# A change to a kernel

A Trainium2 kernel in raw Bass. Each change is traced through the code before it is run; then its result is given, and at the end why.

## The inputs

From the reference program:

~~~python
D_MODEL = 2048
BATCH = 1
SEQ = 256
DEPTH = 1
N_MIXERS = 2
N_META = 16
CONV_WIDTH = 31
HEAD_DIM = 64
N_HEADS = D_MODEL // HEAD_DIM
N_KV_HEADS = N_HEADS // 8
GROUP = N_HEADS // N_KV_HEADS
WINDOW = 128
BLOCK = 128
N_BUCKETS = 32
MAX_DISTANCE = 128
D_FF = ((8 * D_MODEL + 3 * 256 - 1) // (3 * 256)) * 256
QKV_WIDTH = (N_HEADS + 2 * N_KV_HEADS) * HEAD_DIM
RMS_EPS = 1e-6
LN_EPS = 1e-5
NEG_INF = -1e30
CHUNK = 64
CONV_WIDTH_2 = 1024
CONV_K = 3
SGU_WIDTH = 1024
SGU_HEADS = 8
SGU_HEAD_DIM = SGU_WIDTH // SGU_HEADS
SGU_BLOCK = 128
N_BRANCH = 2
IN_COLS = 3 * CONV_WIDTH_2 + 2 * SGU_WIDTH + N_BRANCH * D_MODEL
N_GROUPS = 4
EXPERTS_PER_GROUP = 4
N_EXPERTS = N_GROUPS * EXPERTS_PER_GROUP
TOP_K_INNER = 2
D_EXPERT = D_MODEL // 4
EPS = 1e-6
_drawn_inputs = setup_inputs
def setup_inputs(seed=0):
    out = dict(first_inputs(seed))
    for name, value in second_inputs(seed + 1).items():
        if name != "x":
            out[name + "_2"] = value
    return out
def setup_inputs(seed=0):
    import zlib
    import numpy as np
    out = dict(_drawn_inputs(seed))
    spreads = {}
    factors = {'norm_ffn_post': 3.191,
     'norm_mix_g_2': 3.529,
     'sgu_ln_g_2': 8.0,
     'sgu_ln_b_2': 29.941,
     'sgu_b_s_2': 6.987,
     'norm_ffn_g_2': 4.716,
     'b_router_group_2': 4.571,
     'b_router_expert_2': 64.0,
     'norm_final_g_2': 7.892}
    for name, (base, spread) in spreads.items():
        noise = np.random.default_rng([zlib.crc32(name.encode()), seed]).standard_normal(out[name].shape)
        drawn = base * np.exp(spread * noise) if base else spread * noise
        out[name] = jnp.asarray(drawn.astype(out[name].dtype))
    for name, factor in factors.items():
        out[name] = (out[name] * factor).astype(out[name].dtype)
    return out
~~~

## The kernel

This version passes the check below. Parts that the changes do not touch are left out, as marked.

~~~python
from contextlib import ExitStack, contextmanager
import concourse.bass as bass
from concourse import mybir
ALU = mybir.AluOpType
ACT = mybir.ActivationFunctionType
AX_X = mybir.AxisListType.X
F32 = mybir.dt.float32
F32R = mybir.dt.float32r
BF16 = mybir.dt.bfloat16
I32 = mybir.dt.int32
P = 128
PANEL = 2048
RING = 4
BANK = 512
ds = bass.ds
class Tally:
    def __init__(self, sem):
        self.sem, self.base, self.k = sem, 0, 0
    def mark(self, instruction):
        instruction.then_inc(self.sem, 1)
        self.k += 1
    def wait(self, eng, back=0):
        eng.wait_ge(self.sem, self.base + (self.k - back))
@contextmanager
def rounds(eng, count, *counted):
    before = [t.k for t, _ in counted]
# ... lines 27 to 41 left out
):
    D = x.shape[2]
    T = x.shape[1]
# ... lines 45 to 47 left out
    TOK = T // P
    NC = D // BANK
# ... lines 50 to 54 left out
    CW = conv_w_2.shape[2]
    CT = CW // P
    SW = sgu_ln_g_2.shape[1]
# ... lines 58 to 60 left out
    GROUPS = w_router_group_2.shape[2]
    EXPERTS = w_exp_gate_2.shape[1]
    PER = EXPERTS // GROUPS
    DE = w_exp_gate_2.shape[3]
    ET = DE // P
# ... lines 66 to 69 left out
    A = 0
    B = A + 2 * KT
# ... lines 72 to 79 left out
    G = UP + 2 * CT
    MOE = G + KT
    JOB = 3 * PER * ET
# ... lines 83 to 88 left out
    with ctx:
# ... lines 90 to 92 left out
        def sem(name):
            return ctx.enter_context(nc.semaphore(name))
# ... lines 95 to 99 left out
        raw = sb("raw", [P, RING, PANEL])
        whi = sb("whi", [P, 2, PANEL], F32R)
        wlo = sb("wlo", [P, 2, PANEL], F32R)
        xT = sb("xT", [P, KT * 2 * TM], F32R)
        h = sb("h", [P, TOK, D])
        tmp = sb("tmp", [P, TOK, D])
        gB = sb("gB", [P, D])
# ... lines 107 to 114 left out
        st = sb("st", [P, 96])
# ... lines 116 to 118 left out
        ps = ctx.enter_context(nc.psum_tensor("ps", [P, 8, BANK], F32))
# ... lines 120 to 130 left out
        UT = 2 * KT
# ... lines 132 to 148 left out
        hT, hT_last = (moe_r[:, hT_at + b * 2 * ET * P:hT_at + (b + 1) * 2 * ET * P].rearrange("p (o k c) -> p o k c", o=2, k=ET)
                       for b in range(2))
        iota = moe_f[:, 0:P]
        tok_rows = tmp[:, 0, :]
# ... lines 153 to 155 left out
        V_DW = P
# ... lines 157 to 159 left out
        SSQ, SS, RT, RS, MV, BN, SLOTW = 0, 8, 12, 16, 20, 24, 48
# ... lines 161 to 164 left out
        hi_ready = sem("hi_ready")
        lo_pool = sem("lo_pool")
        lo_ready = sem("lo_ready")
        mm_done = sem("mm_done")
# ... lines 169 to 174 left out
        gain_in = sem("gain_in")
# ... lines 176 to 181 left out
        ssq_ready = sem("ssq_ready")
# ... lines 183 to 185 left out
        xn_ready = sem("xn_ready")
# ... lines 187 to 244 left out
        rows_ready = sem("rows_ready")
        rows_turned = sem("rows_turned")
        xg_hi = sem("xg_hi")
        xg_lo = sem("xg_lo")
        sig_g = sem("sig_g")
        gsl_ready = sem("gsl_ready")
        hid_e = sem("hid_e")
# ... lines 252 to 263 stand in the diff
        w_exp_g = w_exp_gate_2.rearrange("l e d f -> (l e d) f")
        w_exp_u = w_exp_up_2.rearrange("l e d f -> (l e d) f")
        w_exp_d = w_exp_down_2.rearrange("l e f d -> (l e f) d")
        block = ctx.enter_context(nc.Block())
        @block.sync
        def _(sp):
            def panel(n, s, src, rows, first=False):
                slot = s % RING
                if not first:
                    if isinstance(n, int) and n + s - RING < B:
                        sp.wait_ge(lo_pool, n + s - RING + 1)
                    else:
                        sp.wait_ge(lo_ready, n + (s - RING - B + 1))
                dst = raw[:, slot, :].rearrange("p (k c) -> p k c", c=rows)
                sp.dma_start(dst, src).then_inc(raw_in[slot], 16)
            def columns(w, c, width=P):
                return w[:, ds(c, width)].rearrange("(k p) n -> p k n", p=P)
            def rows_of(w, r):
                return w[ds(r, P), :].rearrange("(a p) n -> p a n", p=P)
            for t in range(TOK):
                sp.dma_start(h[:, t, :], x[0, t * P:(t + 1) * P, :]).then_inc(x_in[t], 16)
            for src, at in ((norm_mix_pre, V_PRE), (conv_b_in, V_BIN), (conv_b_dw, V_BDW), (conv_ln_g, V_LG),
                            (conv_ln_b, V_LB), (norm_ffn_pre, V_FPRE), (norm_mix_g_2, V_MIX2)):
                r = src.rearrange("a (k p) -> (a k) p", p=P)
                sp.dma_start(vst[at:at + r.shape[0], 0, :], r).then_inc(vec_in, 16)
            taps = conv_w_dw[0].rearrange("t (k p) -> (t k) p", p=P)
            for q in range(4):
                r = min(P, TAPS * KT - q * P)
                sp.dma_start(vst[0:r, 1 + q, :], taps[q * P:q * P + r, :]).then_inc(vec_in, 16)
            sp.dma_start(vst[0:3 * CT, 5, :], conv_w_2[0].rearrange("t (k p) -> (t k) p", p=P)).then_inc(vec_in, 16)
# ... lines 294 to 297 left out
            with sp.Fori(1, B // 4) as r:
                n = r * 4
                for s in range(4):
                    m, g = divmod(s, 2)
                    slot = s
                    sp.wait_ge(lo_pool, n + (s - RING + 1))
                    dst = raw[:, slot, :].rearrange("p (k c) -> p k c", c=P)
                    sp.dma_start(dst, columns(w_in, n * (P // 2) + (g * D + m * P))).then_inc(raw_in[slot], 16)
# ... lines 306 to 320 left out
            with sp.Fori(0, (8) // 4) as r:
                j = r * 4
                for s in range(4):
                    src = w_in_2[0, ds((j + s) * (2 * P), 2 * P), 3 * CW + SW:3 * CW + 2 * SW]
                    panel(j + ZV, s, src.rearrange("(k p) n -> p k n", p=P), SW)
            with sp.Fori(0, (2 * CT) // 4) as r:
                j = r * 4
                for s in range(4):
                    m, g = divmod(s, 2)
                    panel(j + CH, s, columns(w_in_2[0], j * (P // 2) + (m * P + (1 + g) * CW)), P)
            for first, col, count in ((BG, 0, CT), (U, 3 * CW, CT), (GT, 3 * CW + 2 * SW, 2 * KT)):
                with sp.Fori(0, (count) // 4) as r:
                    j = r * 4
                    for s in range(4):
                        panel(j + first, s, columns(w_in_2[0], (j + s) * P + col), P)
            with sp.Fori(0, (2 * CT) // 4) as r:
                j = r * 4
                for s in range(4):
                    m, g = divmod(s, 2)
                    w = (w_up_conv_2, w_up_sgu_2)[g][0]
                    panel(j + UP, s, columns(w, j * P + m * 2 * P, 2 * P), 2 * P)
            with sp.Fori(0, (KT) // 4) as r:
                j = r * 4
                for s in range(4):
# ... lines 345 to 352 stand in the diff
            def job(n, e0):
                expert_in(w_exp_g, n, 0, e0)
                expert_in(w_exp_u, n, 4, e0)
                with sp.Fori(0, PER - 1) as e:
                    expert_in(w_exp_g, n + e * 12, 8, e0 + e + 1)
                    expert_in(w_exp_u, n + e * 12, 12, e0 + e + 1)
                    expert_down(n + e * 12, 16, e0 + e)
                expert_down(n, JOB - 4, e0 + (PER - 1))
            with sp.Fori(0, GROUPS) as g:
                job(g * JOB + MOE, g * PER)
            sp.wait_ge(jobs_ready, 1)
            extra = nc.sync.value_load(sti[0:1, 0:1], min_val=GROUPS, max_val=GROUPS + 1)
            over = nc.sync.value_load(sti[0:1, 1:2], min_val=0, max_val=GROUPS - 1)
# ... lines 366 to 374 stand in the diff
            own.mark(pool.memset(ident[:, :], 0.0))
            pool.memset(ones[:, :], 1.0).then_inc(ones_ready, 1)
            pool.memset(zrow[:, :], 0.0).then_inc(ones_ready, 1)
            own.wait(pool)
            pool.affine_select(out=ident[:, :], in_=ident[:, :], compare_op=ALU.not_equal, fill=1.0, base=0,
                               pattern=[[-1, P]], channel_multiplier=1).then_inc(ident_ready, 1)
            pool.wait_ge(ssq_ready, 3)
            pool.memset(uext[:, :, 0:PAD], 0.0).then_inc(pad_ready, 1)
            with pool.Fori(0, KT // 2) as r:
                n = r * 4
                for s in range(4):
                    pool.wait_ge(hi_ready, n + (s + 1))
                    pool.tensor_tensor(wlo[:, s % 2, :], raw[:, s, :], whi[:, s % 2, :], ALU.subtract).then_inc(lo_pool, 1)
# ... lines 388 to 392 left out
            pool.dma_start(gB[0:1, :], conv_b_out).then_inc(gain_in, 16)
            pool.wait_ge(open_done, 1)
            pool.dma_start(gB[:, :], norm_mix_post.to_broadcast([P, D])).then_inc(gain_in, 16)
            pool.wait_ge(post_done, 8)
            pool.dma_start(gB[:, :], norm_ffn_post.to_broadcast([P, D])).then_inc(gain_in, 16)
            pool.wait_ge(post_done, 16)
            pool.dma_start(gB[:, 0:SW], sgu_ln_g_2.to_broadcast([P, SW])).then_inc(gain_in, 16)
            pool.dma_start(gB[:, SW:2 * SW], sgu_ln_b_2.to_broadcast([P, SW])).then_inc(gain_in, 16)
            pool.wait_ge(gain_in, 80)
            for t in range(TOK):
                pool.wait_ge(v_norm, t + 1)
                own.mark(pool.tensor_tensor(vbuf[:, t, :], vbuf[:, t, :], gB[:, 0:SW], ALU.mult))
                own.wait(pool)
                pool.tensor_tensor(vbuf[:, t, :], vbuf[:, t, :], gB[:, SW:2 * SW], ALU.add).then_inc(v_ready, 1)
            pool.wait_ge(v_ready, 2)
            pool.dma_start(gB[:, :], norm_ffn_g_2.to_broadcast([P, D])).then_inc(gain_in, 16)
# ... lines 409 to 414 left out
            pool.dma_start(gB[:, :], norm_final_g_2.rearrange("(a d) -> a d", a=1).to_broadcast([P, D])).then_inc(gain_in, 16)
            pool.wait_ge(spat_done, 1)
            own.mark(pool.memset(wsT[:, 0, :], 1.0))
            own.wait(pool)
            pool.affine_select(out=wsT[:, 0, :], in_=wsT[:, 0, :], compare_op=ALU.is_gt, fill=0.0, base=0,
                               pattern=[[1, P]], channel_multiplier=-1).then_inc(tri_ready, 1)
# ... lines 421 to 426 stand in the diff
            fn = nc.scalar.activation
            def hi(n, s):
                if not (isinstance(n, int) and n + s < 2):
                    a.wait_ge(mm_done, n + (s - 1))
                a.wait_ge(raw_in[s % RING], n * 4 + (16 * (s // RING) + 16))
                fn(whi[:, s % 2, :], raw[:, s % RING, :], ACT.Copy).then_inc(hi_ready, 1)
            def root(src, dst, scale, eps):
                fn(dst, src, ACT.Sqrt, bias=eps, scale=scale).then_inc(root_ready, 1)
            def warm(q):
                fn(st[:, WARM + q:WARM + q + 1], st[:, EPS_AT:EPS_AT + 1], ACT.Sqrt)
            def squares(src, t, rows_in=P):
                fn(tiles[0:rows_in, 8 * t:8 * t + 8, :].rearrange("p k c -> p (k c)"), src, ACT.Square,
                   accum_out=st[0:rows_in, SS + t:SS + t + 1]).then_inc(ssq_ready, 1)
            a.dma_start(gB[0:META, :], meta_tokens).then_inc(meta_in, 16)
            a.wait_ge(var_ready, 3)
            warm(2)
# ... lines 443 to 445 left out
            squares(gB[0:META, :], 2, META)
            a.wait_ge(x_in[1], 16)
            squares(h[:, 1, :], 1)
            a.wait_ge(ssq_ready, 3)
            root(st[:, SS:SS + 3], st[:, RT:RT + 3], 1.0 / D, st[:, EPS_AT:EPS_AT + 1])
            a.wait_ge(scale_ready, 1)
            fn(tmp[:, 0, :], h[:, 0, :], ACT.Copy, scale=st[:, RS:RS + 1]).then_inc(xn_ready, 1)
# ... lines 453 to 458 left out
            for k in range(KT):
                a.wait_ge(turned, k + 1)
                fn(xTA[:, k, 0:TM], ps[:, k % 4, 0:TM], ACT.Copy,
                   scale=vcol[:, V_PRE + k:V_PRE + k + 1]).then_inc(xhi_ready, 1)
            hi(0, 1)
            def a_group(g):
                for s in range(4):
# ... lines 466 to 469 left out
                    if s % 2:
                        fn(sgA[:, m, :], ps[:, 4 + s, 0:TM], ACT.Sigmoid,
                           bias=vcol[:, ds(g * 2 + (V_BIN + KT + m), 1)]).then_inc(sig_a, 1)
            def diagonals(g, count):
                a.wait_ge(pe_taps, g * 2 + 2)
                for m in range(2):
                    for q in range(count):
                        tap = TAPS - count + q
                        fn(diag[:, m * KT + q, :], ident[:, :], ACT.Copy,
                           scale=vcol[:, ds(g * 2 + (V_DW + tap * KT + m), 1)]).then_inc(diag_ready, 1)
# ... lines 480 to 485 left out
            for q in range(4):
                a.wait_ge(cent, q + 1)
                fn(tmp[:, q // 2, (q % 2) * 4 * T:(q % 2 + 1) * 4 * T],
                   cv[:, 4 * q:4 * q + 4, :].rearrange("p k c -> p (k c)"), ACT.Square).then_inc(sq_done, 1)
            a.wait_ge(ws_turned, 1)
            for b in range(2):
                fn(wsT[:, 4 * b:4 * b + 4, :].rearrange("p h i -> p (h i)"), ps[:, 2 + b, :], ACT.Copy).then_inc(ws_ready, 1)
            a.wait_ge(sums_done, 2)
            root(ps[:, 0, T:2 * T], rstdb, 1.0 / D, st[:, LN_EPS_AT:LN_EPS_AT + 1])
            def silu_tile(j, s):
                a.wait_ge(z_ready, j + (s + 1))
                a.wait_ge(u_ready, j + (s - 1 + 2))
                fn(sg[:, s % 2, :], xs[:, s % 2, :], ACT.Sigmoid).then_inc(zs_ready, 1)
            def split_act(src, step, s, panel, ready=None):
                if ready is not None:
                    a.wait_ge(ready[0], ready[1])
                if panel is not None:
                    a.wait_ge(mm_done, panel - 1)
                fn(act[:, s % 2, 0, :], src, ACT.Copy).then_inc(act_hi, 1)
# ... lines 505 to 526 left out
            def post(q, n):
                warm(q)
                for t in range(TOK):
                    if t == 0:
                        a.wait_ge(tok_done, q + 1)
                    else:
                        a.wait_ge(mm_done, n)
                    for c in range(NC):
                        b = t * NC + c
                        if b >= 3:
                            a.wait_ge(ssq_ready, 3 + 10 * q + b - 2)
                        fn(wk[:, (b % 3) * BANK:(b % 3 + 1) * BANK], ps[:, b, :], ACT.Square,
                           accum_out=st[:, SSQ + b:SSQ + b + 1]).then_inc(ssq_ready, 1)
# ... lines 540 to 552 left out
            def turn(count, gain, bank):
                for k in range(KT):
                    a.wait_ge(turned, KT * count + k + 1 + (k + 1) % 2)
                    b = bank + k // 2 % 4
                    fn(xT5[:, k, 0:T], ps[:, b, k % 2 * T:k % 2 * T + T], ACT.Copy,
                       scale=vcol[:, gain + k:gain + k + 1]).then_inc(xhi_ready, 1)
            post(0, C)
            turn(1, V_FPRE, 0)
            def half(f, s, bank):
                a.wait_ge(feat_free, f + (s + 4 - 1))
                fn(t1[:, s % 2, :], ps[:, bank, T:2 * T], ACT.Copy).then_inc(feat_half, 1)
            with a.Fori(0, FT // 2) as g:
                for s in range(4):
                    a.wait_ge(mm_done, g * 4 + (C + s + 1))
                    half(g * 4 + F_C, s, 4 + s)
                    hi(g * 4 + C, s + 2)
                    if s % 2:
                        a.wait_ge(feat_free, g * 4 + (F_C + s + 4))
                        a.wait_ge(hid_ready, g * 2 + (s // 2 + 2 - 1))
                        fn(sg[:, s // 2, :], xs[:, s // 2, :], ACT.Sigmoid).then_inc(sig_c, 1)
# ... lines 573 to 590 left out
            for b in range(4):
                fn(vscr[:, b * BANK:(b + 1) * BANK], ps[:, b, :], ACT.Square).then_inc(vsq, 1)
            for b in range(4):
                a.wait_ge(varg, b + 1)
                fn(vscr[:, b * BANK:(b + 1) * BANK], vscr[:, b * BANK:(b + 1) * BANK], ACT.Sigmoid).then_inc(vsig, 1)
            hi(CH, 2)
            for t in range(TOK):
                a.wait_ge(var_ready, 7 + t + 1)
                fn(st[:, RT + t:RT + t + 1], st[:, MV + 2 * t + 1:MV + 2 * t + 2], ACT.Sqrt, bias=st[:, EPS_AT:EPS_AT + 1]).then_inc(root_ready, 1)
            def halves(n0, f0, j, first=False):
                for s in range(4):
                    a.wait_ge(mm_done, j + (n0 + s + 1))
# ... lines 603 to 610 left out
            with a.Fori(0, (CT) // 4) as r:
                j = r * 4
                for s in range(4):
                    f = F_E + U - CH
                    a.wait_ge(mm_done, j + (U + s + 1))
# ... lines 616 to 618 left out
                    fn(sg[:, s % 2, :], xs[:, s % 2, :], ACT.Square).then_inc(usq, 1)
                    a.wait_ge(uarg, j + (s + 1))
                    fn(sg[:, s % 2, :], sg[:, s % 2, :], ACT.Sigmoid).then_inc(usig, 1)
            a.sem_inc(gate_ready, 2)
            def gt_group(j, last=False):
                for s in range(4):
                    f = F_E + GT - CH
                    a.wait_ge(mm_done, j + (GT + s + 1))
# ... lines 627 to 630 left out
                    fn(tile_of(tiles, j, s), xs[:, s % 2, :], ACT.Sigmoid).then_inc(gate_ready, 1)
# ... lines 632 to 634 left out
            a.wait_ge(mm_done, UP)
            for q in range(4):
                src = yc if q < 2 else tiles[:, UT:UT + CT, :]
# ... lines 638 to 640 left out
                fn(xT5[:, 4 * q:4 * q + 4, 0:T], src[:, k:k + 4, :], ACT.Copy).then_inc(pair_hi, 1)
                if q == 1:
                    hi(UP, 1)
            with a.Fori(0, (2 * CT) // 4) as r:
                j = r * 4
                for s in range(4):
                    a.wait_ge(mm_done, j + (UP + s + 1))
# ... lines 648 to 650 left out
            for s in range(2):
                a.wait_ge(fused_done, 1)
                fn(act[:, s, 0, :], tiles[:, s, :], ACT.Copy).then_inc(act_hi, 1)
# ... lines 654 to 662 left out
            warm(4)
            pre(23, 24)
            for t in range(TOK):
                a.wait_ge(xn_ready, 7 + t + 1)
                fn(tH[:, t, :], tmp[:, t, :], ACT.Copy).then_inc(thi_ready, 1)
            for q in range(8):
                a.wait_ge(tt_turned, q + 1)
                fn(tiles[:, 2 * q:2 * q + 2, :].rearrange("p k c -> p (k c)"), ps[:, q, :], ACT.Copy).then_inc(tt_ready, 1)
            a.wait_ge(r_shift, 1)
# ... lines 672 to 686 stand in the diff
            gathered(0, 0)
            for q in range(4):
                if q < 3:
                    gathered(0, q + 1)
                gathered_hi(0, q)
            a.wait_ge(r_shift, 2)
            fn(st[:, 80:88], st[:, 72:80], ACT.Exp).then_inc(r_exp, 1)
            a.wait_ge(jobs_ready, 1)
            jobs = nc.scalar.value_load(sti[0:1, 0:1], min_val=GROUPS, max_val=GROUPS + 1)
            with a.Fori(0, jobs) as jb:
                n = jb * JOB + MOE
                hi(n, 0)
                hi(n, 1)
                result_hi()
# ... lines 701 to 706 left out
                fn(SelT, ps[:, 3, 0:2 * P].rearrange("p (t c) -> p t c", t=TOK), ACT.Copy).then_inc(selT_ready, 1)
                fn(st[:, SLOTW:SLOTW + PER], ps[:, 3, 2 * P:2 * P + PER], ACT.Copy).then_inc(selT_ready, 1)
                def gate_up(n, s0, turn_at):
# ... lines 710 to 714 left out
                    hi(n, s0 + 7)
# ... lines 716 to 719 left out
                gate_up(n, JOB - 16, jb * PER + PER - 1)
                hi(n, JOB - 8)
                gathered(jb * 4 + 4, 0)
                hi(n, JOB - 7)
                gathered(jb * 4 + 4, 1)
                hi(n, JOB - 6)
                gathered_hi(jb * 4 + 4, 0)
                gathered(jb * 4 + 4, 2)
                hi(n, JOB - 5)
                turned_hi(jb * PER + PER, hT_last)
                gathered_hi(jb * 4 + 4, 1)
                hi(n, JOB - 4)
                gathered(jb * 4 + 4, 3)
                gathered_hi(jb * 4 + 4, 2)
                hi(n, JOB - 3)
# ... lines 735 to 747 stand in the diff
            V = nc.vector
            def lo(n, s):
                v.wait_ge(hi_ready, n + (s + 1))
                V.tensor_tensor(wlo[:, s % 2, :], raw[:, s % RING, :], whi[:, s % 2, :], ALU.subtract).then_inc(lo_ready, 1)
            def flat(x3):
                return x3.rearrange("p k c -> p (k c)")
            def tile_of(t, j, s):
                if isinstance(j, int):
                    return t[:, j + s, :]
                return t[:, ds(j + s, 1), :].rearrange("p a c -> p (a c)")
            V.memset(st[:, 0:EPS_AT], 0.0).then_inc(var_ready, 1)
            V.memset(st[:, EPS_AT:EPS_AT + 1], RMS_EPS).then_inc(var_ready, 1)
            V.memset(st[:, LN_EPS_AT:LN_EPS_AT + 1], LN_EPS).then_inc(var_ready, 1)
# ... lines 761 to 765 left out
            V.reciprocal(st[:, RS:RS + 3], st[:, RT:RT + 3]).then_inc(scale_ready, 1)
            v.wait_ge(scale_ready, 1)
            V.tensor_scalar(tmp[:, 1, :], h[:, 1, :], st[:, RS + 1:RS + 2], None, ALU.mult).then_inc(xn_ready, 1)
            V.tensor_scalar(gB[0:META, :], gB[0:META, :], st[0:META, RS + 2:RS + 3], None, ALU.mult).then_inc(xn_ready, 1)
# ... lines 770 to 774 left out
            v.sem_inc(glu_done, 2)
            v.wait_ge(pad_ready, 1)
            def glu(g, m):
                v.wait_ge(sig_a, g * 2 + (m + 1))
                V.scalar_tensor_tensor(out=uext[:, ds(g * 2 + m, 1), PAD:EXT].rearrange("p a c -> p (a c)"),
                                       in0=ps[:, 4 + 2 * m, 0:TM], scalar=vcol[:, ds(g * 2 + (V_BIN + m), 1)],
                                       in1=sgA[:, m, :], op0=ALU.add, op1=ALU.mult).then_inc(glu_done, 1)
            def conv_pair(g, taken, last=False):
                dsts = [cv[:, ds(g * 2 + m, 1), :].rearrange("p a c -> p (a c)") for m in range(2)]
                accs = [ps[:, 1, m * T:(m + 1) * T] for m in range(2)]
                for tap in range(TAPS - taken):
                    if tap == TAPS // 2 and not last:
                        glu(g + 1, 0)
                    for m in range(2):
                        src = uext[:, ds(g * 2 + m, 1), tap:tap + T].rearrange("p a c -> p (a c)")
# ... lines 790 to 793 left out
                        else:
                            own.wait(v, 1)
# ... lines 796 to 798 left out
                own.wait(v)
                for m in range(2):
                    v.wait_ge(pe_taps, g * 2 + (m + 1 + 2))
                    V.tensor_tensor(dsts[m], dsts[m], ps[:, 2 + m, 0:T], ALU.add).then_inc(conv_done, 1)
# ... lines 803 to 811 left out
            own.wait(v)
# ... lines 813 to 819 left out
            own.wait(v)
            v.sem_inc(u_ready, 2)
            def norm_tile(j, s):
# ... lines 823 to 826 left out
                own.wait(v)
                gcol = vcol[:, ds(j + (V_LG + s), 1)]
                bcol = vcol[:, ds(j + (V_LB + s), 1)]
                V.tensor_scalar(t, t, gcol, bcol, ALU.mult, ALU.add).then_inc(z_ready, 1)
# ... lines 831 to 834 left out
            def split_act(src, s, count):
                v.wait_ge(act_hi, count)
                V.tensor_tensor(act[:, s % 2, 1, :], src, act[:, s % 2, 0, :], ALU.subtract).then_inc(act_lo, 1)
# ... lines 838 to 857 left out
            def post(q, gain, n):
                v.wait_ge(gain_in, gain)
# ... lines 860 to 1025 left out
            for q in range(4):
                src = yc if q < 2 else tiles[:, UT:UT + CT, :]
# ... lines 1028 to 1063 left out
            for t in range(TOK):
# ... lines 1065 to 1068 left out
                for c in range(NC):
                    hc = h[:, t, c * BANK:(c + 1) * BANK]
# ... lines 1071 to 1076 left out
            at = [0]
# ... lines 1078 to 1179 left out
            def result_lo(count, chunks=range(NC)):
                for c in chunks:
                    v.wait_ge(y_hi, count + (c + 1))
                    V.tensor_tensor(yh[:, 1, c * BANK:(c + 1) * BANK], ps[:, 4 + c, :], yh[:, 0, c * BANK:(c + 1) * BANK],
                                    ALU.subtract).then_inc(y_lo, 1)
            def take(t, count, chunks=range(NC), bank=4):
                for c in chunks:
                    v.wait_ge(scat_done, count + (NC * t + c + 1))
                    hc = h[:, t, c * BANK:(c + 1) * BANK]
                    V.tensor_tensor(hc, hc, ps[:, bank + c, :], ALU.add).then_inc(add_done, 1)
# ... lines 1190 to 1192 left out
            def hidden(n, last, weight, count):
                v.wait_ge(mm_done, n + last)
# ... lines 1195 to 1205 left out
            jobs = nc.vector.value_load(sti[0:1, 0:1], min_val=GROUPS, max_val=GROUPS + 1)
            with v.Fori(0, jobs) as jb:
# ... lines 1208 to 1244 left out
                gate_up(n, JOB - 16, jb * PER + PER, jb * PER + PER - 1)
                lo(n, JOB - 8)
                hidden(n, JOB - 8, SLOTW + PER - 1, jb * PER + PER)
                lo(n, JOB - 7)
                lo(n, JOB - 6)
                gathered_lo(jb * 4 + 4, 0)
                lo(n, JOB - 5)
                turned_lo(jb * PER + PER, hT_last)
                gathered_lo(jb * 4 + 4, 1)
                lo(n, JOB - 4)
                gathered_lo(jb * 4 + 4, 2)
                lo(n, JOB - 3)
# ... lines 1257 to 1272 stand in the diff
            tr = nc.tensor.transpose
            pe.wait_ge(ident_ready, 1)
            pe.wait_ge(ones_ready, 2)
            pe.wait_ge(vec_in, 16 * 12)
            for r in range(6):
# ... lines 1278 to 1280 left out
            def a_hi_products(k, slot, bank):
                w = whi[:, slot, k * P:(k + 1) * P]
                mm(ps[:, bank, 0:TM], w, xTA[:, k, 0:TM], start=(k == 0), stop=False)
                mm(ps[:, bank, 0:TM], w, xTA[:, k, TM:2 * TM], start=False, stop=False)
            pe.sem_inc(pe_taps, 2)
            pe.wait_ge(xn_ready, 3)
            pe.wait_ge(vec_ready, 1)
            pe.wait_ge(hi_ready, 1)
# ... lines 1289 to 1304 left out
            def a_group(g, first=False, sums=True):
                for s in range(4):
                    bank = 4 + s
                    if not first:
                        pe.wait_ge(glu_done, g * 2 + (s // 2 - 2 + 1 + 2))
                    if not (first and s == 0):
                        pe.wait_ge(hi_ready, g * 4 + (s + 1))
# ... lines 1312 to 1317 left out
                    i.then_inc(mm_done, 1)
# ... lines 1319 to 1322 left out
            def conv_taps(g, back, count):
# ... lines 1324 to 1326 left out
                for m in range(2):
                    for q in range(count):
                        tap = TAPS - count + q
                        pe.wait_ge(diag_ready, g * (2 * PE_TAPS) + (2 * back * PE_TAPS + m * count + q + 1))
                        src = uext[:, ds(g * 2 + (2 * back + m), 1), tap:tap + T].rearrange("p a c -> p (a c)")
                        i = mm(ps[:, 2 + m, 0:T], diag[:, m * KT + q, :], src, start=(q == 0), stop=(q == count - 1))
                    i.then_inc(pe_taps, 1)
            def conv_sums(g, at):
                pe.wait_ge(conv_done, g * 2 + (at + 2))
                for m in range(2):
                    src = cv[:, ds(g * 2 + (at + m), 1), :].rearrange("p a c -> p (a c)")
# ... lines 1338 to 1351 left out
            for q in range(4):
                pe.wait_ge(sq_done, q + 1)
                for k in range(4):
                    at = (q % 2) * 4 * T + k * T
                    i = mm(ps[:, 0, T:2 * T], ones[:, :], tmp[:, q // 2, at:at + T], start=False, stop=True, skip_group_check=True)
            i.then_inc(sums_done, 1)
            pe.wait_ge(gain_in, 16)
# ... lines 1359 to 1364 left out
            def row_panel(n, s, step):
                pe.wait_ge(hi_ready, n + (s + 1))
# ... lines 1367 to 1376 left out
                pe.wait_ge(lo_ready, n + (s + 1 - B))
                all_banks(0, wlo).then_inc(mm_done, 1)
            def last_row_panel(n, s, step):
                pe.wait_ge(hi_ready, n + (s + 1))
                pe.wait_ge(act_hi, step)
                pe.wait_ge(act_lo, step)
                for t in range(TOK):
                    for part, w in ((0, whi), (1, whi), (0, wlo)):
                        if w is wlo:
                            pe.wait_ge(lo_ready, n + (s + 1 - B))
# ... lines 1387 to 1401 left out
            def turn(count, bank):
                pe.wait_ge(xn_ready, 3 + 2 * count)
                for q in range(KT // 2):
                    if q >= 4:
                        pe.wait_ge(xlo_ready, KT * count + 2 * (q - 3))
                    for k in range(2):
                        for t in range(TOK):
                            at = (2 * q + k) * P
                            i = tr(ps[:, bank + q % 4, k * T + t * P:k * T + (t + 1) * P], tmp[:, t, at:at + P], ident[:, :])
                    i.then_inc(turned, 2)
            def feature_panel(n, s, f, bank, k0=0, count=KT, part=0, width=P, arrival=None):
# ... lines 1413 to 1415 left out
                for k in range(count):
                    at = k * width + part * P
# ... lines 1418 to 1422 left out
                for k in range(count):
                    at = k * width + part * P
# ... lines 1425 to 1444 left out
            for q in range(8):
# ... lines 1446 to 1453 left out
                pe.wait_ge(hi_ready, ZV + q + 1)
# ... lines 1455 to 1457 left out
                pe.wait_ge(lo_ready, ZV + q + 1 - B)
                banks(0, wlo).then_inc(mm_done, 1)
# ... lines 1460 to 1464 left out
            for hd in range(HEADS):
                for t in range(TOK):
                    at = (hd % 2) * T + t * P
# ... lines 1468 to 1471 left out
            def up_group(j, arrival=None):
                for s in range(4):
# ... lines 1474 to 1477 left out
                    i.then_inc(mm_done, 1)
# ... lines 1479 to 1510 left out
            mm(ps[:, 1, 8:12], ones[:, :], ohg[:, 4:8], start=False, stop=True).then_inc(rank_done, 1)
            pe.wait_ge(tlo_ready, 2)
            gates = wk[:, GATE:GATE + 8]
            def gather(count, q):
                if not (isinstance(count, int) and count + q == 0):
                    pe.wait_ge(rows_ready, count + q)
# ... lines 1517 to 1521 left out
            def turn_rows(count, q):
                pe.wait_ge(rows_ready, count + (q + 1))
# ... lines 1524 to 1528 left out
            def in_panel(n, s, q, bank):
                pe.wait_ge(hi_ready, n + (s + 1))
                for o in range(2):
                    for k in range(4):
                        mm(ps[:, bank, :], xg[:, o, 4 * q + k, :], whi[:, s % 2, k * DE:(k + 1) * DE],
                           start=(q == 0 and o == 0 and k == 0), stop=False)
                pe.wait_ge(lo_ready, n + (s + 1 - B))
                for k in range(4):
                    i = mm(ps[:, bank, :], xg[:, 0, 4 * q + k, :], wlo[:, s % 2, k * DE:(k + 1) * DE],
                           start=False, stop=(q == 3 and k == 3))
                i.then_inc(mm_done, 1)
            def expert_in(n, s0, bank):
                for q in range(4):
                    in_panel(n, s0 + q, q, bank)
            def down_panel(n, s, r, src):
                def banks(o, w):
                    for c in range(NC):
                        i = mm(ps[:, 4 + c, :], src[:, o, r, :], w[:, s % 2, c * BANK:(c + 1) * BANK],
                               start=False, stop=True, skip_group_check=True)
                    return i
                pe.wait_ge(hi_ready, n + (s + 1))
                banks(0, whi)
# ... lines 1551 to 1566 stand in the diff
            def scatter_second(jb, c):
                pe.wait_ge(add_done, jb * 8 + (24 + c + 1))
                scatter(1, 4, (c,))
            for b in range(4, 8):
                open_bank(b)
            pe.wait_ge(tri_ready, 3)
            pe.wait_ge(sel_ready, 2)
            gather(0, 0)
            for q in range(4):
                if q < 3:
                    gather(0, q + 1)
                turn_rows(0, q)
            pe.wait_ge(jobs_ready, 1)
            jobs = nc.tensor.value_load(sti[0:1, 0:1], min_val=GROUPS, max_val=GROUPS + 1)
            with pe.Fori(0, jobs) as jb:
                n = jb * JOB + MOE
                pe.wait_ge(xg_hi, jb * 4 + 4)
                pe.wait_ge(xg_lo, jb * 4 + 4)
                in_panel(n, 0, 0, 0)
                in_panel(n, 1, 1, 0)
# ... lines 1587 to 1612 left out
                pe.wait_ge(add_done, jb * 8 + (24 + 2 * NC))
# ... lines 1614 to 1623 left out
                in_panel(n, JOB - 12, 0, 1)
                in_panel(n, JOB - 11, 1, 1)
                in_panel(n, JOB - 10, 2, 1)
# ... lines 1627 to 1630 left out
                in_panel(n, JOB - 9, 3, 1)
                gather(jb * 4 + 4, 1)
                pe.wait_ge(hT_lo, jb * PER + PER - 1)
                down_panel(n, JOB - 8, 0, hT)
                turn_rows(jb * 4 + 4, 0)
                gather(jb * 4 + 4, 2)
                down_panel(n, JOB - 7, 1, hT)
                turn_hidden(jb * PER + PER)
                turn_rows(jb * 4 + 4, 1)
                down_panel(n, JOB - 6, 2, hT)
                gather(jb * 4 + 4, 3)
                turn_rows(jb * 4 + 4, 2)
                down_panel(n, JOB - 5, 3, hT)
# ... lines 1644 to 1655 stand in the diff
        'sgu_w_s_2', 'sgu_b_s_2', 'w_up_conv_2', 'w_up_sgu_2', 'w_out_2', 'norm_ffn_g_2', 'w_router_group_2',
        'b_router_group_2', 'w_router_expert_2', 'b_router_expert_2', 'w_exp_gate_2', 'w_exp_up_2',
        'w_exp_down_2', 'norm_final_g_2']
def kernel(**inputs):
    import numpy as np
# ... lines 1661 to 1672 left out
~~~

## The check

Each version is built for the chip and then run in the instruction-level simulator with its race detector on. The run must end, and the outputs must be finite and agree with the reference within bounds. A version can fail by a data race, a semaphore race, a deadlock, NaN or inf, wrong values, a read of memory that it has not written, or a refusal by the build. The simulator fills memory that was never written with NaN and refuses most reads of bytes that still belong to an earlier tile.

## Change 1, to the kernel above

~~~diff
--- before.py
+++ after.py
@@ -252,12 +252,20 @@
         hid_turned = sem("hid_turned")
         hT_hi = sem("hT_hi")
         hT_lo = sem("hT_lo")
+        y_full = sem("y_full")
         y_hi = sem("y_hi")
         y_lo = sem("y_lo")
         scat_done = sem("scat_done")
         add_done = sem("add_done")
-        fin_ready = sem("fin_ready")
         out_done = sem("out_done")
+        fin_scat = sem("fin_scat")
+        fin_added = sem("fin_added")
+        fin_gained = sem("fin_gained")
+        fin_sq = sem("fin_sq")
+        fin_sum = sem("fin_sum")
+        fin_scale = sem("fin_scale")
+        fin_t0 = sem("fin_t0")
+        fin_t1 = sem("fin_t1")
         act_own = sem("act_own")
         dve_own = sem("dve_own")
         pool_own = sem("pool_own")
@@ -345,8 +353,8 @@
                     panel(j + G, s, rows_of(w_out_2[0], (j + s) * P), D)
             def expert_in(w, n, s0, e):
                 for q in range(4):
-                    src = w[ds(e * D + q * (ET * P), ET * P), :].rearrange("(k p) f -> p k f", p=P)
-                    panel(n, s0 + q, src, DE)
+                    src = w[ds(e * D + q * (ET * P), ET * P), :].rearrange("(a p k) f -> p a (k f)", a=1, p=P)
+                    panel(n, s0 + q, src, ET * DE)
             def expert_down(n, s0, e):
                 for r in range(ET):
                     panel(n, s0 + r, w_exp_d[ds(e * DE + r * P, P), :].rearrange("(a p) n -> p a n", p=P), D)
@@ -366,9 +374,12 @@
             with sp.If(extra > GROUPS):
                 job(MOE + GROUPS * JOB, over * PER)
             sp.end_ifs()
-            sp.wait_ge(fin_ready, 2)
-            sp.dma_start(out[0].rearrange("(t p) d -> p t d", p=P), tmp[:, :, :]).then_inc(out_done, 16)
-            sp.wait_ge(out_done, 16)
+            for half in range(2):
+                at = half * (D // 2)
+                for t, done in enumerate((fin_t0, fin_t1)):
+                    sp.wait_ge(done, 2 * half + 2)
+                    sp.dma_start(out[0, t * P:(t + 1) * P, at:at + D // 2], tmp[:, t, at:at + D // 2]).then_inc(out_done, 16)
+            sp.wait_ge(out_done, 64)
         @block.gpsimd
         def _(pool):
             own = Tally(pool_own)
@@ -421,6 +432,11 @@
             pool.wait_ge(mm_done, MOE)
             pool.iota(iota.bitcast(I32), pattern=[[1, P]], base=1, channel_multiplier=0).then_inc(tri_ready, 1)
             pool.memset(SelT.bitcast(F32), 0.0).then_inc(tri_ready, 1)
+            pool.wait_ge(gain_in, 112)
+            for c in range(NC):
+                pool.wait_ge(fin_added, 2 * c + 2)
+                pool.tensor_tensor(tmp[:, 1, c * BANK:(c + 1) * BANK], h[:, 1, c * BANK:(c + 1) * BANK],
+                                   gB[:, c * BANK:(c + 1) * BANK], ALU.mult).then_inc(fin_gained, 1)
         @block.scalar
         def _(a):
             own = Tally(act_own)
@@ -672,15 +688,20 @@
             fn(st[:, 64:72], st[:, 56:64], ACT.Exp).then_inc(r_exp, 1)
             def gathered(count, q):
                 a.wait_ge(gath_done, count + (q + 1))
-                fn(tok_rows[:, q * BANK:(q + 1) * BANK], ps[:, 0, :], ACT.Copy).then_inc(rows_ready, 1)
+                fn(tok_rows[:, q * BANK:(q + 1) * BANK].rearrange("s (k p) -> s k p", p=P),
+                   ps[:, 0, :].rearrange("s (p k) -> s k p", p=P), ACT.Copy).then_inc(rows_ready, 1)
             def gathered_hi(count, q):
                 a.wait_ge(rows_turned, count + (q + 1))
                 fn(xg[:, 0, 4 * q:4 * q + 4, :].rearrange("p k c -> p (k c)"), ps[:, 3 - 2 * (q % 2), :], ACT.Copy).then_inc(xg_hi, 1)
             def turned_hi(count, dst):
                 a.wait_ge(hid_turned, count)
                 fn(dst[:, 0, :, :].rearrange("p k c -> p (k c)"), ps[:, 2, :], ACT.Copy).then_inc(hT_hi, 1)
-            def result_hi():
+            def result_hi(count=None):
                 for c in range(NC):
+                    if count is not None and c < NC - 1:
+                        a.wait_ge(y_full, count + c + 1)
+                    elif count is not None:
+                        a.wait_ge(mm_done, jobs * JOB + MOE)
                     fn(yh[:, 0, c * BANK:(c + 1) * BANK], ps[:, 4 + c, :], ACT.Copy).then_inc(y_hi, 1)
             def silu_gate():
                 fn(gsl, ps[:, 0, :], ACT.Sigmoid).then_inc(sig_g, 1)
@@ -735,13 +756,21 @@
                 hi(n, JOB - 2)
                 gathered_hi(jb * 4 + 4, 3)
                 hi(n, JOB - 1)
-            a.wait_ge(mm_done, jobs * JOB + MOE)
-            result_hi()
+            warm(5)
+            result_hi(jobs * (NC - 1) - (NC - 1))
+            for c in range(NC):
+                for t in range(TOK):
+                    a.wait_ge(fin_added, 2 * c + t + 1)
+                    fn(raw[:, c, t * BANK:(t + 1) * BANK], h[:, t, c * BANK:(c + 1) * BANK], ACT.Square,
+                       accum_out=st[:, SSQ + NC * t + c:SSQ + NC * t + c + 1]).then_inc(fin_sq, 1)
+            a.wait_ge(fin_sum, 2)
             for t in range(TOK):
-                a.wait_ge(add_done, jobs * 8 + (24 + NC * (t + 1)))
-                fn(tmp[:, t, :], h[:, t, :], ACT.Square, accum_out=st[:, SS + t:SS + t + 1]).then_inc(ssq_ready, 1)
-                a.wait_ge(ssq_ready, 25 + t + 1)
                 root(st[:, SS + t:SS + t + 1], st[:, RT + t:RT + t + 1], 1.0 / D, st[:, EPS_AT:EPS_AT + 1])
+            a.wait_ge(fin_scale, 2)
+            for c in range(NC):
+                a.wait_ge(fin_gained, c + 1)
+                tc = tmp[:, 1, c * BANK:(c + 1) * BANK]
+                fn(tc, tc, ACT.Copy, scale=st[:, RS + 1:RS + 2]).then_inc(fin_t1, 1)
         @block.vector
         def _(v):
             own = Tally(dve_own)
@@ -1257,16 +1286,25 @@
                 lo(n, JOB - 2)
                 gathered_lo(jb * 4 + 4, 3)
                 lo(n, JOB - 1)
-            result_lo(jobs * 4)
-            take(0, jobs * 8)
-            take(1, jobs * 8, bank=0)
+            result_lo(jobs * 4, (0, 1))
+            for c in range(NC):
+                for t in range(TOK):
+                    v.wait_ge(fin_scat, 2 * c + t + 1)
+                    hc = h[:, t, c * BANK:(c + 1) * BANK]
+                    V.tensor_tensor(hc, hc, ps[:, 4 * (1 - t) + c, :], ALU.add).then_inc(fin_added, 1)
+                if c + 2 < NC:
+                    result_lo(jobs * 4, (c + 2,))
+            v.wait_ge(fin_sq, TOK * NC)
+            for t in range(TOK):
+                V.reduce_sum(st[:, SS + t:SS + t + 1], st[:, SSQ + NC * t:SSQ + NC * (t + 1)], AX_X).then_inc(fin_sum, 1)
             for t in range(TOK):
                 v.wait_ge(root_ready, 14 + t + 1)
-                own.mark(V.reciprocal(st[:, RS + t:RS + t + 1], st[:, RT + t:RT + t + 1]))
-                own.wait(v)
-                v.wait_ge(gain_in, 112)
-                V.scalar_tensor_tensor(out=tmp[:, t, :], in0=h[:, t, :], scalar=st[:, RS + t:RS + t + 1],
-                                       in1=gB[:, :], op0=ALU.mult, op1=ALU.mult).then_inc(fin_ready, 1)
+                V.reciprocal(st[:, RS + t:RS + t + 1], st[:, RT + t:RT + t + 1]).then_inc(fin_scale, 1)
+            v.wait_ge(fin_scale, 1)
+            for c in range(NC):
+                V.scalar_tensor_tensor(out=tmp[:, 0, c * BANK:(c + 1) * BANK], in0=h[:, 0, c * BANK:(c + 1) * BANK],
+                                       scalar=st[:, RS:RS + 1], in1=gB[:, c * BANK:(c + 1) * BANK],
+                                       op0=ALU.mult, op1=ALU.mult).then_inc(fin_t0, 1)
         @block.tensor
         def _(pe):
             mm = nc.tensor.matmul
@@ -1551,16 +1589,24 @@
                 banks(1, whi)
                 pe.wait_ge(lo_ready, n + (s + 1 - B))
                 banks(0, wlo).then_inc(mm_done, 1)
+            def last_down_panel(n, s, r, src):
+                pe.wait_ge(hi_ready, n + (s + 1))
+                pe.wait_ge(lo_ready, n + (s + 1 - B))
+                for c in range(NC):
+                    for o, w in ((0, whi), (1, whi), (0, wlo)):
+                        i = mm(ps[:, 4 + c, :], src[:, o, r, :], w[:, s % 2, c * BANK:(c + 1) * BANK],
+                               start=False, stop=True, skip_group_check=True)
+                    i.then_inc(y_full if c < NC - 1 else mm_done, 1)
             def turn_hidden(count):
                 pe.wait_ge(hid_e, count)
                 for k in range(ET):
                     i = tr(ps[:, 2, k * P:(k + 1) * P], hid[:, k * P:(k + 1) * P], ident[:, :])
                 i.then_inc(hid_turned, 1)
-            def scatter(t, bank, chunks=range(NC)):
+            def scatter(t, bank, chunks=range(NC), done=None):
                 for c in chunks:
                     mm(ps[:, bank + c, :], SelT[:, t, :], yh[:, 0, c * BANK:(c + 1) * BANK], start=True, stop=False)
                     mm(ps[:, bank + c, :], SelT[:, t, :], yh[:, 1, c * BANK:(c + 1) * BANK],
-                       start=False, stop=True).then_inc(scat_done, 1)
+                       start=False, stop=True).then_inc(done or scat_done, 1)
             def scatter_first(jb, c):
                 pe.wait_ge(y_lo, jb * 4 + (c + 1))
                 scatter(0, 4, (c,))
@@ -1644,12 +1690,14 @@
                 pe.wait_ge(hT_lo, jb * PER + PER)
                 down_panel(n, JOB - 4, 0, hT_last)
                 turn_rows(jb * 4 + 4, 3)
-                for r in range(1, ET):
+                for r in range(1, ET - 1):
                     down_panel(n, JOB - 4 + r, r, hT_last)
-            pe.wait_ge(y_lo, jobs * 4 + 4)
-            scatter(0, 4)
+                last_down_panel(n, JOB - 1, ET - 1, hT_last)
             pe.wait_ge(xg_lo, jobs * 4 + 4)
-            scatter(1, 0)
+            for c in range(NC):
+                pe.wait_ge(y_lo, jobs * 4 + c + 1)
+                scatter(0, 4, (c,), fin_scat)
+                scatter(1, 0, (c,), fin_scat)
 _INS = ['x', 'meta_tokens', 'conv_w_in', 'conv_b_in', 'conv_w_dw', 'conv_b_dw', 'conv_ln_g', 'conv_ln_b',
         'conv_w_out', 'conv_b_out', 'norm_mix_pre', 'norm_mix_post', 'norm_ffn_pre', 'norm_ffn_post',
         'ffn_w_gate', 'ffn_w_up', 'ffn_w_down', 'norm_mix_g_2', 'w_in_2', 'conv_w_2', 'sgu_ln_g_2', 'sgu_ln_b_2',
~~~

### Trace

1. Hunks in order.
   - Semaphores: `fin_ready` goes. `y_full`, `fin_scat`, `fin_added`, `fin_gained`, `fin_sq`, `fin_sum`, `fin_scale`, `fin_t0`, `fin_t1` come, a net of eight.
   - `expert_in`: the row order inside a 512-row panel changes, through `raw`.
   - SP tail: four stores of [128, 1024] from `tmp`, `out_done` to 64.
   - Pool tail: `gain_in` 112, then h·gB into `tmp[:, 1]`, `fin_gained`.
   - ACT: `gathered` permutes its columns; `result_hi` takes a count; a new tail with `warm(5)`, squares into `raw`, roots, a scaled copy of `tmp[:, 1]`.
   - DVE: a new tail with `fin_added`, `fin_sum`, `fin_scale`, `fin_t0`.
   - PE: `last_down_panel`, `scatter` with `done`, a new tail per chunk.

2. Does the permuted panel still meet the right activations? D=2048, DE=512, ET=4. The source `"(a p k) f -> p a (k f)"` with a=1 has shape [128, 1, 2048], and `panel` views the slot with c=2048 as [128, 1, 2048], so the shapes match. Then raw[p, k·512+f] = W[512q+4p+k, f]. `gathered` writes position k·128+p of `tok_rows` from `ps[:, 0, 4p+k]`. For p=5, k=2 that is column 22 of the chunk, and the weight row is 512q+22. `in_panel` pairs block 4q+k of `xg` with `whi[k*DE:(k+1)*DE]`, the same k. The transpose lines in `turn_rows` are left out, but blocks of 128 per k match the [p, k, c] shape of `xg`. A strided fp32 read of PSUM by ScalarE is allowed. The contraction is consistent.

3. `y_full` counts. `last_down_panel` runs once per job and gives three increments plus one `mm_done`, replacing the one that `down_panel` gave. With jobs=4 the total is 12. ACT's tail passes count 3·4−3=9 and waits for 10, 11, 12, then `mm_done` at 4·48+MOE. With jobs=5 the count is 12 and the waits are 13, 14, 15. In the loop, `result_hi()` without a count follows `hi(n, 1)`, which waits `mm_done` ≥ n, the whole previous job. These counts agree.

4. Banks during the overlap: could ACT read a bank that PE writes? PE finishes all three products of bank 4+c before its increment; ACT then reads bank 4 while PE writes bank 5. The Trainium skill's PSUM page says matmuls complete in program order and different banks do not collide. The tail scatter to bank 4+c waits `y_lo` ≥ jobs·4+c+1, which DVE gives after reading that bank, itself after ACT's `y_hi`. Banks 0–3 are opened after `xg_lo` ≥ jobs·4+4, the same wait as in the removed tail. No collision follows.

5. Can the tail deadlock? DVE does `result_lo` for chunks 0 and 1. PE then scatters c=0, `fin_scat` 1 and 2; DVE adds banks 4 and 0 (`4 * (1 - t) + c`), then does `result_lo` of chunk 2, `y_lo` +3, and PE passes c=2. Chunk 3 is released after the adds of c=1. At the end `fin_scat`=8 and `fin_added`=8. The removed `scat_done` and `add_done` increments have no printed waiter after the loops. It runs through.

6. ACT squares write `raw[:, c, 0:1024]`. The last readers of `raw` are ACT's `hi` and DVE's `lo`. PE waits `lo_ready` for the last panel before `y_full`, and ACT writes after `fin_added`, later still. The panel DMAs all landed before their `hi`. Closed by `pe.wait_ge(lo_ready, n + (s + 1 - B))` in `last_down_panel`.

7. Statistics. `fin_sq` reaches 8 before `reduce_sum` over SSQ columns 0–3 and 4–7, matching `SSQ + NC * t + c`. ACT waits `fin_sum` 2, then two roots take `root_ready` to 15 and 16, which DVE awaits. Reciprocals give `fin_scale` 1 and 2; DVE waits for 1 before using RS, ACT for 2 before RS+1. WARM is set in a line left out, so column WARM+5 cannot be placed.

8. Pool and SP. Pool waits `fin_added` 2c+2, so row tile 1 of chunk c is summed; it reads h and gB in SBUF, legal for it. ACT scales chunk c in place after `fin_gained` c+1. SP waits 2 and 4 on each of `fin_t0`, `fin_t1`, matching two chunks per half, and 4·16=64. `tmp[:, 0]` was read by `turn_rows` on PE before the scatters, so its overwrite is ordered.

9. Which waits left with the removed DVE block? It held `own.wait(v)`, replaced by `v.wait_ge(fin_scale, 1)`, and `v.wait_ge(gain_in, 112)`. The new DVE tail still reads `in1=gB[:, c * BANK:(c + 1) * BANK]` for row tile 0. Who writes those bytes? Pool's `pool.dma_start(gB[:, :], norm_final_g_2...).then_inc(gain_in, 16)`. The increments are 16 conv_b_out, 32, 48, 64, 80, 96, and this one makes 112.

10. Is the landing of that DMA ordered before DVE's read some other way? `pool.wait_ge(gain_in, 112)` now stands on Pool only, after the `tri_ready` increments, so `tri_ready` does not carry it. After that wait Pool's only signal is `fin_gained`. Its one reader is ACT's last loop, `a.wait_ge(fin_gained, c + 1)`, which comes after ACT's roots and after `fin_scale` 2. DVE's last wait on ACT is `root_ready` 16, earlier in ACT's order. So `fin_sq`, `fin_sum`, `root_ready`, `fin_scale` and `fin_scat` carry nothing about this DMA. `fin_t0` may even run before Pool has passed its wait.

11. The Trainium skill's DMA page says a transfer's data is known to have landed only when its completion semaphore has reached its full count; issue order from Pool gives nothing. In time the load was issued long before, ahead of the MoE jobs, so the values would likely be right; nothing printed orders the read, though. DVE lines left out could hold another wait for 112, but the deleted wait stood at the first printed use of the final gain.

12. Weighing: layout, counts, banks and the progress of the tail close. The finding is DVE's read of `gB` in the `fin_t0` loop, unordered with the DMA write of `norm_final_g_2`. It holds on every schedule as a missing order, and a race detector is expected to report it; wrong values are less likely since the load is early. The forecast is a data race on `gB`.

Verdict before the run: it fails with a data race (chance of passing: 14 in 100).

### Result

The version failed with a data race.

~~~text
RaceCondition: Single-core race (core 0)
READ(gB) without proper synchronization with prior op WRITE(gB) that updates gain_in to 112, but this READ only waited on gain_in >= 96. The prior op is SDMA packets on SWDGE queue 0 (qPoolDynamic) engines 0,1,2,3,4,5,6,7,8,9,10,11,12,13,14,15 (#9 on engine 0).
Prior Instruction I-1127 :  PL DMACopy wait:S[xn_ready]>=9 out=[dt.float32@gB_set:[[2048, 128], [1, 2048]]] in=[dt.float32@in_norm_final_g_2_set:[[0, 128], [1, 2048]]] queue=qPoolDynamic mode=Copy oob_is_err=True cce_op=AluOpType.bypass single_packet=False ant_dge_precooked=False  update:S[gain_in]+=16
Current Instruction I-5648 : DVE TensorScalarPtr wait:S[fin_scale]>=1 out=[dt.float32@tmp_set:[[4096, 128], [1, 512]]] in=[dt.float32@h_set:[[4096, 128], [1, 512]], dt.float32@st_set+16:[[96, 128], [1, 1]], dt.float32@gB_set:[[2048, 128], [1, 512]]] op0=AluOpType.mult reverse0=False op1=AluOpType.mult reverse1=False apply_transpose=False is_tensor_scalar_addr=False is_scalar_tensor_tensor=True is_tensor_tensor_scan=False negate_second_output=False  update:S[fin_t0]++1
~~~

## Why change 1 failed

Another version passed the same check. Against the failing version:

~~~diff
--- before.py
+++ after.py
@@ -757,7 +757,7 @@
                 gathered_hi(jb * 4 + 4, 3)
                 hi(n, JOB - 1)
             warm(5)
-            result_hi(jobs * (NC - 1) - (NC - 1))
+            result_hi(jobs * (NC - 1))
             for c in range(NC):
                 for t in range(TOK):
                     a.wait_ge(fin_added, 2 * c + t + 1)
@@ -1301,6 +1301,7 @@
                 v.wait_ge(root_ready, 14 + t + 1)
                 V.reciprocal(st[:, RS + t:RS + t + 1], st[:, RT + t:RT + t + 1]).then_inc(fin_scale, 1)
             v.wait_ge(fin_scale, 1)
+            v.wait_ge(gain_in, 112)
             for c in range(NC):
                 V.scalar_tensor_tensor(out=tmp[:, 0, c * BANK:(c + 1) * BANK], in0=h[:, 0, c * BANK:(c + 1) * BANK],
                                        scalar=st[:, RS:RS + 1], in1=gB[:, c * BANK:(c + 1) * BANK],
@@ -1622,6 +1623,7 @@
                 if q < 3:
                     gather(0, q + 1)
                 turn_rows(0, q)
+            pe.sem_inc(y_full, NC - 1)
             pe.wait_ge(jobs_ready, 1)
             jobs = nc.tensor.value_load(sti[0:1, 0:1], min_val=GROUPS, max_val=GROUPS + 1)
             with pe.Fori(0, jobs) as jb:
~~~

The message names the pair. The write is I-1127, Pool's `pool.dma_start(gB[:, :], norm_final_g_2...)`, which takes `gain_in` to 112. The read is I-5648, DVE's `V.scalar_tensor_tensor(out=tmp[:, 0, ...` with `in1=gB[:, c * BANK:(c + 1) * BANK]`, waiting only on `fin_scale` ≥ 1.

Seven increments of 16 make 112, so the 96 that DVE had waited for covers only the loads up to `norm_ffn_g_2`. The passing kernel held `v.wait_ge(gain_in, 112)` in its last DVE loop, and the change deleted it with that loop. The 112 wait was put on Pool instead, whose one later signal, `fin_gained`, is read only by ACT after DVE's last wait on ACT; it cannot order this read.

The repair line `v.wait_ge(gain_in, 112)` before the `fin_t0` loop restores the order; it is a cure. The other differing lines raise `y_full` and ACT's count by the same `NC - 1`, so they leave the `gB` race alone.

The deciding rule is in the Trainium skill's DMA page: data has landed only when the full completion count has arrived. A chip lacks the order too. There the load is issued once `xn_ready` reaches 9, and all the MoE jobs run between it and the read, so a stale gain is improbable in practice, but nothing forbids it; not run.

The trace in hindsight. The forecast was right. Steps 9 and 10 decided it: the deleted wait, the recount 16 to 112, and the proof that `fin_gained` reaches ACT too late to help DVE. The doubt in step 11, whether an omitted DVE line waits for 112, is settled by the message: DVE had waited only for 96. Step 2 rested partly on the omitted body of `turn_rows`, and step 7 left the `WARM` column open; this failure settles neither, but the version that passed keeps both lines and came out right. The expected correct values in step 11 remain not run.

To carry over. When a kernel's tail is rewritten and its work split over engines, list every wait in the removed block and check that each engine still reading a DMA-filled buffer waits itself for the full count, or is signalled by an engine that did.
